# A change to a kernel

A Trainium2 kernel in raw Bass for eight cores. Each change is traced through the code before it is run; then its result is given, and at the end why.

## The inputs

From the reference program:

~~~python
D_MODEL = 1024
BATCH = 1
SEQ = 512
DEPTH = 1
MLA_HEADS = 8
MLA_NOPE = 64
MLA_ROPE = 32
MLA_V = 64
MLA_Q_RANK = 384
MLA_KV_RANK = 256
RET_HEADS = 4
RET_DK = 64
RET_DV = 128
RET_CHUNK = 128
FF_DIM = 2816
Q_BLOCK = 128
ROPE_BASE = 10000.0
NORM_EPS = 1e-6
GN_EPS = 1e-6
IN_SIZES = (MLA_Q_RANK, MLA_KV_RANK, MLA_ROPE,
            RET_HEADS * RET_DK, RET_HEADS * RET_DK, RET_HEADS * RET_DV, RET_HEADS * RET_DV,
            D_MODEL, D_MODEL)
IN_WIDTH = sum(IN_SIZES)
kernel_name = "hybrid_mla_retention_gated_macaron"
_drawn_inputs = setup_inputs
def setup_inputs(seed: int = 0) -> dict:
    key = jax.random.key(seed)
    ks = jax.random.split(key, 24)
    f32 = jnp.float32
    def w(k, shape, fan_in):
        return jax.random.normal(k, (DEPTH,) + shape, f32) * (fan_in ** -0.5)
    def gain(k, n):
        return 1.0 + 0.02 * jax.random.normal(k, (DEPTH, n), f32)
    return {
        "x": jax.random.normal(ks[0], (BATCH, SEQ, D_MODEL), f32),
        "positions": jnp.broadcast_to(jnp.arange(SEQ, dtype=jnp.int32), (BATCH, SEQ)),
        "ffn1_pre_w": gain(ks[1], D_MODEL),
        "ffn1_w1": w(ks[2], (D_MODEL, 2 * FF_DIM), D_MODEL),
        "ffn1_w2": w(ks[3], (FF_DIM, D_MODEL), FF_DIM),
        "ffn1_post_w": gain(ks[4], D_MODEL),
        "mix_pre_w": gain(ks[5], D_MODEL),
        "w_in": w(ks[6], (D_MODEL, IN_WIDTH), D_MODEL),
        "mla_q_norm_w": gain(ks[7], MLA_Q_RANK),
        "mla_w_uq": w(ks[8], (MLA_Q_RANK, MLA_HEADS * (MLA_NOPE + MLA_ROPE)), MLA_Q_RANK),
        "mla_kv_norm_w": gain(ks[9], MLA_KV_RANK),
        "mla_w_ukv": w(ks[10], (MLA_KV_RANK, MLA_HEADS * (MLA_NOPE + MLA_V)), MLA_KV_RANK),
        "ret_gn_w": gain(ks[11], RET_HEADS * RET_DV),
        "w_branch_mla": w(ks[12], (MLA_HEADS * MLA_V, D_MODEL), MLA_HEADS * MLA_V),
        "w_branch_ret": w(ks[13], (RET_HEADS * RET_DV, D_MODEL), RET_HEADS * RET_DV),
        "w_out": w(ks[14], (D_MODEL, D_MODEL), D_MODEL),
        "mix_post_w": gain(ks[15], D_MODEL),
        "ffn2_pre_w": gain(ks[16], D_MODEL),
        "ffn2_w1": w(ks[17], (D_MODEL, 2 * FF_DIM), D_MODEL),
        "ffn2_w2": w(ks[18], (FF_DIM, D_MODEL), FF_DIM),
        "ffn2_post_w": gain(ks[19], D_MODEL),
    }
def setup_inputs(seed=0):
    import zlib
    import numpy as np
    out = dict(_drawn_inputs(seed))
    spreads = {}
    factors = {'ffn1_post_w': 3.93,
     'mla_q_norm_w': 8.0,
     'mla_kv_norm_w': 8.0,
     'ret_gn_w': 32.568,
     'mix_post_w': 11.041,
     'ffn2_pre_w': 19.289,
     'ffn2_post_w': 34.744}
    for name, (base, spread) in spreads.items():
        noise = np.random.default_rng([zlib.crc32(name.encode()), seed]).standard_normal(out[name].shape)
        drawn = base * np.exp(spread * noise) if base else spread * noise
        out[name] = __import__('jax').numpy.asarray(drawn.astype(out[name].dtype))
    for name, factor in factors.items():
        out[name] = (out[name] * factor).astype(out[name].dtype)
    return out
~~~

## The kernel

This version passes the check below. Parts that the changes do not touch are left out, as marked.

~~~python
import math
import concourse.bass as bass
from concourse import mybir
F32 = mybir.dt.float32
F32R = mybir.dt.float32r
I32 = mybir.dt.int32
ACT = mybir.ActivationFunctionType
ALU = mybir.AluOpType
AX = mybir.AxisListType
CORES = 8
P = 128
D = 1024
KD = D // P
T = 512
TB = T // P
OWN = T // CORES
FF = 2816
NJ = FF // P
PART = [8, 7, 7]
PART0 = [0, 8, 15]
QR, KVR = 384, 256
NQ, NKV = QR // P, KVR // P
HEADS, NOPE, ROPE, DV = 8, 64, 32, 64
DQK = NOPE + ROPE
RH, RDK, RDV = 4, 64, 128
EPS = 1e-6
ROPE_BASE = 10000.0
MASKED = -1e30
HALF = D // 2
HP = HEADS // 2
QUARTER = HALF // 2
BY_COLUMN = [half * HP + c for c in range(HP) for half in range(2)]
UNIT = KD * P
W1_UNITS, W2_UNITS = 2 * NJ, len(PART) * KD
RING = 4
HALVES = [slice(0, T // 2), slice(T // 2, T)]
KV_UNITS = ["ckv0", "ckv1", "kr", "rk0", "rk1", "rv0", "rv1", "rv2", "rv3", "kn", "v"]
UF1 = 0
UM = UF1 + W1_UNITS + W2_UNITS
U_END = UM + len(KV_UNITS)
UNIT_OF = {name: UM + i for i, name in enumerate(KV_UNITS)}
W1_COLS = [512, 512, 384]
W1_COL0 = [0, 512, 1024]
OWN_PRODUCTS = ([("cqrq", KD, QR + RH * RDK, 2), ("rg", KD, RH * RDV, 4), ("gm", KD, D, 2), ("gr", KD, D, 2),
                 ("uq", NQ, HEADS * P, 2), ("br", 4, D, 2), ("bm", 4, D, 2), ("wo", KD, D, 2)]
                + [(f"w1_{i}", KD, 4 * w, 1) for i, w in enumerate(W1_COLS)] + [("w2", NJ, D, 2)])
OWN_UNITS = [(name, k0, min(step, rows - k0), width) for name, rows, width, step in OWN_PRODUCTS
# ... lines 48 to 51 left out
OWN_SIZE = 2048
RQ = RH * RDK
CQ0 = (QR + RQ) // 2
EARLY_SLOTS, SLOTS = 8, 15
RING_SLOTS, LATENT_SLOT, KEY_SLOTS, INPUT_SLOTS = (8, 9, 10, 11), 12, (13, 14), (15, 16)
EARLY_UNITS = [u[0] for u in OWN_UNITS].index("br")
SLOT_ORDER = [12, 6, 7, 0, 1, 9, 11, 2, 3, 4, 5, 8, 10, 13, 14]
SLOT_OF = [INPUT_SLOTS[n - OWN_UNIT0["uq"]] if u[0] == "uq" else
           n % EARLY_SLOTS if n < EARLY_UNITS else SLOT_ORDER[(n - EARLY_UNITS) % SLOTS]
           for n, u in enumerate(OWN_UNITS)]
TURN_OF = [SLOT_OF[:n + 1].count(SLOT_OF[n]) for n in range(len(OWN_UNITS))]
PRE1, POST1, PREM, CKV = 0, 1, 3, 5
SPLIT = {POST1: 1}
CHUNKS = [KD, KD, 1, KD, KD, NKV]
FIRST_HALF = (POST1, PREM)
SQ0 = [sum(CHUNKS[:n]) for n in range(len(CHUNKS) + 1)]
AS_IT_IS = (CKV,)
# ... lines 69 to 75 left out
NCOLS = _at
BY_UNIT = ["ckv0", "ckv1", "kr", "rk0", "rk1", "rvb0", "rvb1", "rvb2", "rvb3"]
PRODUCTS = [("ckv0", 0, 1), ("ckv1", 1, 1), ("kr", 2, 1), ("rk0", 3, 1), ("rown", 5, 1), ("rk1", 4, 1), ("cqrq", 5, 1),
# ... lines 79 to 86 left out
BY_MADE = [name for name, _, _ in PRODUCTS if name not in BY_UNIT]
BANK = {name: bank for name, bank, _ in PRODUCTS}
MADE = {name: i + 1 for i, name in enumerate(BY_MADE)}
READ = {name: sum(r for _, b, r in PRODUCTS[:i + 1] if b == bank) for i, (name, bank, _) in enumerate(PRODUCTS)}
READERS = {name: r for name, _, r in PRODUCTS}
RELEASE, _count = [], 0
LAST_PART = {"bm": "bm1", "wo": "wo1", "w1_0": "u0", "w1_1": "u1", "w1_2": "u2", "w2": "f"}
# ... lines 94 to 99 left out
def pi_parts(n):
    rest, out = 2 * math.pi, []
    for i in range(n):
        step = 2.0 ** (-9 - 12 * i)
        part = math.floor(rest / step) * step if i < n - 1 else rest
        out.append(part)
        rest -= part
    return out
def build(nc, x, pos, wf1, wkv, wown, cols, consts, rows, mask, decay, out):
    top = [-(-nc.sbuf_base // 128) * 128]
    def at(name, shape, dt, offset):
        return nc.alloc_sbuf_tensor_at(name, shape, dt, offset=offset)
    def place(name, shape, dt):
        size = (math.prod(shape[1:]) * 4 + 31) // 32 * 32
        top[0] += size
        return at(name, shape, dt, top[0] - size)
# ... lines 116 to 119 left out
    raw, whi, wlo = ([at(f"{n}{s}", [P, UNIT], dt, raw_at + 4 * UNIT * (RING * i + lies[s])) for s in range(RING)]
                     for i, (n, dt) in enumerate((("raw", F32), ("whi", F32R), ("wlo", F32R))))
    xh_at = top[0]
    xh = place("xh", [P, KD, T], F32R)
    xl = place("xl", [P, KD, T], F32R)
    fo = at("fo", [P, KD, T], F32, xh_at)
    sq = [place(f"sq{s}", [P, T], F32) for s in range(2)]
    av = [place(f"av{s}", [P, T], F32) for s in range(2)]
    acc_at = top[0]
    acc = place("acc", [P, T], F32)
    rsb = place("rsb", [P, T], F32)
# ... lines 131 to 146 left out
    hres = at("hres", [P, KD, T], F32, u + 90112)
# ... lines 148 to 199 left out
    psum = nc.alloc_psum_tensor("psum", [P, 8, T], F32)
    COL, BC, SECOND = 6, 7, 3
    def g(name, i=0, rows=slice(0, P)):
        return gain[rows, COLS[name] + i:COLS[name] + i + 1]
    def gains(name, n):
        return gain[:, COLS[name]:COLS[name] + n]
    sems = ("blank_ready first0 first1 first_hi first_lo raw0 raw1 raw2 raw3 cols_landed cst_landed hi_ready "
            "lo_ready unit_used x0 x1 x2 x3 x4 x5 x6 x7 xh_ready xl_ready sq_ready acc_ready col_ready "
            "rms_ready rc_ready dg_ready bc_ready rsb_ready rscol_ready gs_ready silu_ready sgr_ready a_ready "
            "ah_ready al_ready f_copied fs_ready h_ready pos_landed preloaded half_done chain act_chain "
# ... lines 210 to 214 left out
    S = {n: nc.alloc_semaphore(n) for n in sems}
    def s3(e, lhs_hi, lhs_lo, rhs_hi, rhs_lo, dst, start, stop):
        e.matmul(dst, lhs_hi, rhs_hi, start=start, stop=False, skip_group_check=True)
        e.matmul(dst, lhs_hi, rhs_lo, start=False, stop=False, skip_group_check=True)
        return e.matmul(dst, lhs_lo, rhs_hi, start=False, stop=stop, skip_group_check=True)
    def bank_free(e, name):
        before = READ[name] - READERS[name]
        if before:
            e.wait_ge(S[f"bank{BANK[name]}_read"], before)
    def made(e, name):
        e.wait_ge(S["made"], MADE[name])
    def frees(ins, name):
        ins.then_inc(S[f"bank{BANK[name]}_read"], 1)
    def was_read(e, name):
        e.wait_ge(S[f"bank{BANK[name]}_read"], READ[name])
    def of(name, rows=slice(0, P), cols=slice(0, T)):
        return psum[rows, BANK[name], cols]
    A, B = slice(0, OWN), slice(OWN, P)
    def o_block(i, rows):
        return of(f"o{i}", rows, slice(0, 2 * P)).rearrange("p (c t) -> p c t", c=2)[:, :, rows]
    def load(e, src, n0):
        if n0 >= RING:
            e.wait_ge(S["lo_ready"], n0 - RING + 1)
        e.dma_start(raw[n0 % RING][:], src).then_inc(S[f"raw{n0 % RING}"], 16)
    def load_half(e, src, n0, half):
        cols = slice(UNIT // 2 * half, UNIT // 2 * (half + 1))
        e.dma_start(raw[n0][:, cols], src[:, cols]).then_inc(S[f"raw{n0}" if half else f"first{n0}"], 16)
    def split_hi_half(e, n0, half):
        cols = slice(UNIT // 2 * half, UNIT // 2 * (half + 1))
        e.wait_ge(S[f"raw{n0}" if half else f"first{n0}"], 16)
        e.activation(whi[n0][:, cols], raw[n0][:, cols], ACT.Copy).then_inc(S["hi_ready" if half else "first_hi"], 1)
    def split_lo_half(e, n0, half):
        cols = slice(UNIT // 2 * half, UNIT // 2 * (half + 1))
        e.wait_ge(S["hi_ready" if half else "first_hi"], n0 + 1)
        e.tensor_tensor(wlo[n0][:, cols], raw[n0][:, cols], whi[n0][:, cols].bitcast(F32),
                        ALU.subtract).then_inc(S["lo_ready" if half else "first_lo"], 1)
    def split_hi(e, n0):
        if n0 >= U_END:
            return
        e.wait_ge(S[f"raw{n0 % RING}"], 16 * (n0 // RING + 1))
        if n0 >= RING:
            e.wait_ge(S["unit_used"], n0 - RING + 1)
        e.activation(whi[n0 % RING][:], raw[n0 % RING][:], ACT.Copy).then_inc(S["hi_ready"], 1)
    def split_lo(e, n0):
        if n0 >= U_END:
            return
        e.wait_ge(S["hi_ready"], n0 + 1)
        e.tensor_tensor(wlo[n0 % RING][:], raw[n0 % RING][:], whi[n0 % RING][:].bitcast(F32),
                        ALU.subtract).then_inc(S["lo_ready"], 1)
    def tile(n0, k):
        return whi[n0 % RING][:, P * k:P * k + P], wlo[n0 % RING][:, P * k:P * k + P]
    def blocks_of(n):
        return (0, 1) if n in FIRST_HALF else (2, 3) if n - 1 in FIRST_HALF else range(TB)
    def tokens_of(n):
        return slice(P * blocks_of(n)[0], P * (blocks_of(n)[-1] + 1))
    BY_HALVES = (PREM, PREM + 1)
    def square_at(n, i):
        return (sq + av)[i % 4] if n in BY_HALVES else sq[(SQ0[n] + i) % 2]
    def square(e, n, i, src, cols=slice(0, T)):
        slots = 4 if n in BY_HALVES else 2
        if i >= slots:
            e.wait_ge(S["acc_ready"], AC0[n] + i - slots + 1)
        elif n:
            e.wait_ge(S["col_ready"], n - 1 if n == PREM + 1 else n)
        if i == 2 and n == PREM:
            e.wait_ge(S["al_ready"], NJ)
        e.activation(square_at(n, i)[:, cols], src, ACT.Square).then_inc(S["sq_ready"], 1)
    def accumulate(e, n, i):
        if i == CHUNKS[n] - 1 and n in AS_IT_IS:
            return
        e.wait_ge(S["sq_ready"], SQ0[n] + i + 1)
        t = slice(0, T) if n == POST1 and i < KD - SPLIT[n] else tokens_of(n)
        src = square_at(n, i)[:, t]
        if i == 0 and n - 1 != POST1:
            if n:
                e.wait_ge(S["col_ready"], n - 1 if n == PREM + 1 else n)
            e.tensor_copy(acc[:, t], src).then_inc(S["acc_ready"], 1)
        else:
            e.wait_ge(S["acc_ready"], AC0[n] + i)
            e.tensor_tensor(acc[:, t], acc[:, t], src, ALU.add).then_inc(S["acc_ready"], 1)
    def sum_columns(e, n):
        if n:
            e.wait_ge(S["rms_ready"], n)
        last_sq = square_at(n, CHUNKS[n] - 1)
        sources = [acc, last_sq] if n in AS_IT_IS else [acc]
        e.wait_ge(S["acc_ready"], AC0[n + 1])
        for b in blocks_of(n):
            for i, src in enumerate(sources):
                if src is last_sq and b == blocks_of(n)[0]:
                    e.wait_ge(S["sq_ready"], SQ0[n + 1])
                mm = e.matmul(psum[:, COL, b:b + 1], src[:, P * b:P * b + P], ones[:, 0:1],
                              start=i == 0, stop=i == len(sources) - 1)
        mm.then_inc(S["col_ready"], 1)
    def root(e, n, width, halve=False):
        e.wait_ge(S["col_ready"], n + 1)
        if n:
            e.wait_ge(S["rc_ready"], n)
        c = slice(blocks_of(n)[0], blocks_of(n)[-1] + 1)
        e.activation(rms[:, c], psum[:, COL, c], ACT.Sqrt, bias=g("eps4" if halve else "eps"),
                     scale=(4.0 if halve else 1.0) / width).then_inc(S["rms_ready"], 1)
    def invert(e, n):
        e.wait_ge(S["rms_ready"], n + 1)
        if n:
            e.wait_ge(S["dg_ready"], n)
        c = slice(blocks_of(n)[0], blocks_of(n)[-1] + 1)
        e.reciprocal(rcol[:, c], rms[:, c]).then_inc(S["rc_ready"], 1)
        e.wait_ge(S["rc_ready"], n + 1)
        if n:
            e.wait_ge(S["bc_ready"], n)
        shape = [P, c.stop - c.start, P]
        e.tensor_tensor(dg[:, c, :], ident[:, None, :].broadcast_to(shape), rcol[:, c, None].broadcast_to(shape),
                        ALU.mult).then_inc(S["dg_ready"], 1)
    def broadcast(e, n):
        e.wait_ge(S["dg_ready"], n + 1)
        if n == PREM:
            e.wait_ge(S["fs_ready"], KD)
        elif n in (POST1, PREM + 1, CKV):
            e.wait_ge(S["rsb_ready"], {POST1: 1, PREM + 1: 2, CKV: 3}[n])
        b = SECOND if n == POST1 + 1 else BC
        t = tokens_of(n)
        e.matmul(psum[:, b, t], ones, dg[:].rearrange("p b t -> p (b t)")[:, t], start=True,
                 stop=True).then_inc(S["bc_ready"], 1)
    preloads = [0]
    def preload(e, func):
        if preloads[0]:
            e.wait_ge(S["preloaded"], preloads[0])
        e.activation(unread[:], g("eps"), func).then_inc(S["preloaded"], 1)
        preloads[0] += 1
    def keep_rs(e, n):
        e.wait_ge(S["bc_ready"], n + 1)
        if n == PREM:
            e.wait_ge(S["al_ready"], NJ)
        t = tokens_of(n)
        e.activation(rsb[:, t], psum[:, BC, t], ACT.Copy).then_inc(S["rsb_ready"], 1)
    PRE = ("pre1", "prem")
    def entered(s, half, k):
        return k + 1 if s == 0 else KD + KD * half + k + 1
    def enter_act(e, s, k, half=0):
        t = HALVES[half] if s else slice(0, T)
        if s == 0:
            if k == 0:
                e.wait_ge(S["cols_landed"], 16)
            e.wait_ge(S[f"x{k}"], 16)
        else:
            e.wait_ge(S["h_ready"], KD * half + k + 1)
        e.activation(xh[:, k, t], hres[:, k, t], ACT.Copy, scale=g(PRE[s], k)).then_inc(S["xh_ready"], 1)
        if s and half:
            square(e, PREM + 1, k, hres[:, k, t], t)
    def enter_dve(e, s, k, half=0):
        t = HALVES[half] if s else slice(0, T)
        e.wait_ge(S["xh_ready"], entered(s, half, k))
        e.scalar_tensor_tensor(out=xl[:, k, t], in0=hres[:, k, t], scalar=g(PRE[s], k),
                               in1=xh[:, k, t].bitcast(F32), op0=ALU.mult, op1=ALU.subtract).then_inc(S["xl_ready"], 1)
    def last_out(e, half):
        t = HALVES[half]
        src = psum[:, 5 - half, t]
        square(e, POST1 + half, KD - 1 if half == 0 else 0, src, t)
        e.activation(fo[:, KD - 1, t], src, ACT.Copy, scale=g("post1", KD - 1)).then_inc(S["f_copied"], 1)
    SPLIT_AT = (1, 5)
    SUM_AT, CAST_AT = (1, 3), (4, 6)
    LAG = 2
    WARM_START = 28
    block = nc.Block()
    with block as block:
        @block.sync
        def _(sp):
            load_half(sp, wf1[0], 0, 0)
            sp.dma_start(gain[:], cols).then_inc(S["cols_landed"], 16)
            for k in range(KD):
                sp.dma_start(hres[:, k, :], x[:, k, :]).then_inc(S[f"x{k}"], 16)
                if k == 0:
                    load_half(sp, wf1[1], 1, 0)
                if k == KD // 2 - 1:
                    for n in range(2):
                        load_half(sp, wf1[n], n, 1)
            load(sp, wf1[2], 2)
            sp.dma_start(cst[:], consts).then_inc(S["cst_landed"], 16)
            load(sp, wf1[3], 3)
            sp.dma_start(posi[:], pos).then_inc(S["pos_landed"], 16)
            for n in range(RING, UM):
                load(sp, wf1[n], n)
            for n in range(UM, UM + RING):
                load(sp, wkv[n - UM], n)
            def own(n):
                name, _, rows_in, width = OWN_UNITS[n]
                slot = SLOT_OF[n]
                if TURN_OF[n] > 1:
                    done, value = RELEASE[max(m for m in range(n) if SLOT_OF[m] == slot)]
                    sp.wait_ge(S[done], value)
                elif slot < EARLY_SLOTS:
                    sp.wait_ge(S["unit_used"], UM - 2 + (slot >= 2) + (slot >= 3))
                elif slot in INPUT_SLOTS:
                    sp.wait_ge(S["unit_used"], UNIT_OF["rv1"] + 1)
                elif slot in KEY_SLOTS:
                    made(sp, "s3")
                elif slot == LATENT_SLOT:
                    sp.wait_ge(S["cnl_ready"], NKV)
                    sp.wait_ge(S["rqT_ready"], 2)
                elif slot in RING_SLOTS[::2]:
                    made(sp, "v3")
                else:
                    sp.wait_ge(S["unit_used"], UNIT_OF["rv3"] + 1)
                size = rows_in * width
                sp.dma_start(wring[slot][:, 0:size], wown[n][:, 0:size]).then_inc(S[f"own{slot}"], 16)
            before = {UM + RING: 4, UM + RING + 3: EARLY_SLOTS - 4}
            early = iter(range(EARLY_SLOTS))
            for n in range(UM + RING, U_END):
                for _ in range(before.get(n, 0)):
                    own(next(early))
                load(sp, wkv[n - UM], n)
            sp.dma_start(maskb[:], mask).then_inc(S["mask_landed"], 16)
            sp.wait_ge(S["sin_ready"], 4)
            sp.dma_start(dec[:], decay).then_inc(S["dec_landed"], 16)
            sp.dma_start(postm_row[:], rows[:, 0, :]).then_inc(S["postm_landed"], 16)
            for n in range(EARLY_SLOTS, len(OWN_UNITS)):
                own(n)
                if n == EARLY_UNITS:
                    sp.dma_start(post2_row[:], rows[:, 1, :]).then_inc(S["post2_landed"], 16)
            for i in range(2):
                part = slice(QUARTER * i, QUARTER * (i + 1))
                sp.wait_ge(S["fin_ready"], i + 1)
                sp.dma_start(out[:, part], fin[:, part]).then_inc(S["out_landed"], 16)
            sp.wait_ge(S["out_landed"], 2 * 16)
        @block.tensor
        def _(pe):
            def first_units(s, n0, banks):
                for half in range(2 if s else 1):
                    t = HALVES[half] if s else slice(0, T)
                    lags = [LAG if s and half == 0 and c == 2 else 0 for c in range(len(banks))]
                    for step in range(KD + max(lags)):
                        if step < KD:
                            pe.wait_ge(S["xl_ready"], entered(s, half, step))
                        for c, dst in enumerate(banks):
                            k = step - lags[c]
                            if not 0 <= k < KD:
                                continue
                            if s == 0 and k == 0:
                                pe.wait_ge(S["first_lo"], n0 + c + 1)
                            if k == (0 if s else KD // 2) and half == 0:
                                pe.wait_ge(S["lo_ready"], n0 + c + 1)
                            hi, lo = tile(n0 + c, k)
                            mm = s3(pe, hi, lo, xh[:, k, t], xl[:, k, t], psum[:, dst, t], k == 0, k == KD - 1)
                            if k == KD - 1 and (half or not s):
                                mm.then_inc(S["unit_used"], 1)
                        if s and step == SUM_AT[half]:
                            sum_columns(pe, (POST1 + 1, PREM)[half])
                        if s and step == CAST_AT[half]:
                            broadcast(pe, (POST1 + 1, PREM)[half])
            def unit8(n0, dst, ks=range(KD)):
                if ks[0] == 0:
                    pe.wait_ge(S["lo_ready"], n0 + 1)
                for k in ks:
                    hi, lo = tile(n0, k)
                    mm = s3(pe, hi, lo, xh[:, k, :], xl[:, k, :], dst, k == 0, k == KD - 1)
                if ks[-1] == KD - 1:
                    mm.then_inc(S["unit_used"], 1)
            pe.wait_ge(S["blank_ready"], 1)
            for _ in range(WARM_START):
                pe.matmul(psum[:, BC, 0:P], rsb[:, 0:P], rsb[:, 0:P], start=True, stop=True)
            first_units(0, 0, (0, 2))
            unit8(2, psum[:, 1, :])
            unit8(3, psum[:, 3, :], range(1))
            pe.wait_ge(S["cst_landed"], 16)
            sum_columns(pe, PRE1)
            unit8(3, psum[:, 3, :], range(1, 3))
            broadcast(pe, PRE1)
            unit8(3, psum[:, 3, :], range(3, KD))
            for j in range(2, NJ):
                for up, done in enumerate(("gs_ready", "a_ready")):
                    pe.wait_ge(S[done], j - 1)
                    unit8(2 * j + up, psum[:, j % 2 + 2 * up, :])
            nb = W1_UNITS
            for m in range(KD - 1):
                if m >= 2:
                    pe.wait_ge(S["sq_ready"], SQ0[POST1] + m - 1)
                for part, tiles_in in enumerate(PART):
                    n0 = nb + 3 * m + part
                    pe.wait_ge(S["lo_ready"], n0 + 1)
                    if m < 2:
                        pe.wait_ge(S["al_ready"], PART0[part] + tiles_in)
                    for k in range(tiles_in):
                        j = PART0[part] + k
                        hi, lo = tile(n0, k)
                        mm = s3(pe, hi, lo, ah[:, j, :], al[:, j, :], psum[:, 4 + m % 2, :], j == 0, j == NJ - 1)
                    mm.then_inc(S["unit_used"], 1)
            n0 = nb + 3 * (KD - 1)
            tiles_of = [(n0 + part, k, k == n - 1) for part, n in enumerate(PART) for k in range(n)]
            for half in range(2):
                t = HALVES[half]
                pe.wait_ge(S["sq_ready"], SQ0[POST1] + KD - 2 + half)
                for j, (n, k, last) in enumerate(tiles_of):
                    if k == 0:
                        pe.wait_ge(S["lo_ready"], n + 1)
                    hi, lo = tile(n, k)
                    mm = s3(pe, hi, lo, ah[:, j, t], al[:, j, t], psum[:, 5 - half, t], j == 0, j == NJ - 1)
                    if half and last:
                        mm.then_inc(S["unit_used"], 1)
                    if half and j == 3:
                        sum_columns(pe, POST1)
# ... lines 514 to 517 left out
            def project(name, ks=range(KD)):
                if ks[0] == 0:
                    bank_free(pe, name)
                unit8(UNIT_OF[name], of(name), ks)
            first_units(1, UM, (0, 1, 2))
            pe.wait_ge(S["fs_ready"], 2 * KD)
            project("rk0", range(2))
            sum_columns(pe, PREM + 1)
# ... lines 526 to 534 left out
            def ret_values(i):
                n0 = UNIT_OF[f"rv{i}"]
                pe.wait_ge(S["lo_ready"], n0 + 1)
                for b in range(TB):
                    if i == 0:
                        bank_free(pe, f"rvb{b}")
                    for kk in range(2):
# ... lines 542 to 544 left out
                        mm = s3(pe, xh[:, k, blk], xl[:, k, blk], whi[n0 % RING][:, w], wlo[n0 % RING][:, w],
                                of(f"rvb{b}"), k == 0, k == KD - 1)
                mm.then_inc(S["unit_used"], 1)
            def own_rows(name):
                for n in range(OWN_UNIT0[name], len(OWN_UNITS)):
                    unit, k0, rows_in, width = OWN_UNITS[n]
                    if unit != name:
                        return
                    pe.wait_ge(S[f"own{SLOT_OF[n]}"], 16 * TURN_OF[n])
                    for r in range(rows_in):
                        yield k0 + r, wring[SLOT_OF[n]], r * width, r == rows_in - 1
            def own_product(name, lhs, widths):
                bank_free(pe, name)
                total = OWN_PRODUCTS[[p[0] for p in OWN_PRODUCTS].index(name)][1]
                for k, w, col, last in own_rows(name):
                    for rows_out, c0, width in ((A, 0, widths[0]), (B, widths[0], widths[1])):
                        mm = pe.matmul(of(name, rows_out, slice(0, width)), lhs(k), w[:, col + c0:col + c0 + width],
                                       start=k == 0, stop=k == total - 1, skip_group_check=True)
                    if last and k < total - 1:
                        mm.then_inc(S["own_used"], 1)
                mm.then_inc(S["made"], 1)
            def turn(name, src, n):
                for c in range(n):
                    mm = pe.transpose(of(name, cols=slice(P * c, P * c + P)), src(c), ident)
                return mm
            def pair_sum(name, parts, ready, count):
                bank_free(pe, name)
                pe.wait_ge(S[ready], count)
                for i, col in enumerate(parts):
                    mm = pe.matmul(of(name, cols=slice(0, 1)), pair, col, start=i == 0, stop=i == len(parts) - 1)
                mm.then_inc(S["made"], 1)
# ... lines 576 to 659 left out
            def turn_probs(c):
                bank_free(pe, f"pT{c}")
                pe.wait_ge(S["prob_ready"], c + 1)
                turn(f"pT{c}", lambda b: sm[:, c, P * b:P * b + P], TB).then_inc(S["made"], 1)
            def attend(i):
                bank_free(pe, f"o{i}")
                for c in range(2 * i, 2 * i + 2):
                    was_read(pe, f"pT{c}")
                    for b in range(TB):
                        mm = pe.matmul(of(f"o{i}", cols=slice(P * (c % 2), P * (c % 2) + P)),
                                       vtok[:, b, P * c:P * c + P], pT[c // 2][:, c % 2, b, :], start=b == 0,
                                       stop=b == TB - 1, skip_group_check=True)
                mm.then_inc(S["made"], 1)
# ... lines 673 to 677 left out
            def half_columns(name, lhs, units, i, start=True, stop=True):
                for n, (k, w, col, _) in enumerate(units):
                    if name == "bm" and i == 0 and k % 2 == 0:
                        was_read(pe, f"o{k // 2}")
                    for c0, rows_out in ((QUARTER * i, A), (HALF + QUARTER * i, B)):
                        mm = pe.matmul(of(f"{name}{i}", rows_out, slice(0, QUARTER)), lhs(k),
                                       w[:, col + c0:col + c0 + QUARTER], start=start and n == 0,
                                       stop=stop and n == len(units) - 1, skip_group_check=True)
                return mm
# ... lines 687 to 690 left out
            def turn_half(name, src, i):
                bank_free(pe, name)
                for c in range(2):
                    at_col = QUARTER * i + P * c
                    mm = pe.transpose(of(name, cols=slice(P * c, P * c + P)), src[:, at_col:at_col + P], ident)
                mm.then_inc(S["made"], 1)
            units = list(own_rows("wo"))
            def mixer_out(part, i):
                was_read(pe, f"mT{part}")
                return half_columns("wo", lambda n: mT[:, BY_COLUMN[n] % HP, BY_COLUMN[n] // HP, :],
                                    units[HP * part:HP * part + HP], i, start=part == 0, stop=part == 1)
# ... lines 702 to 713 left out
            def keep_clock(n):
                for _ in range(n):
                    pe.matmul(of("g0", cols=slice(0, P)), ident, ident, start=True, stop=True)
# ... lines 717 to 723 left out
            def turn_act(i):
                bank_free(pe, f"aT{i}")
                was_read(pe, f"u{i}")
                c0 = W1_COL0[i]
                turn(f"aT{i}", lambda c: act2[:, c0 + P * c:c0 + P * c + P], W1_COLS[i] // P).then_inc(S["made"], 1)
# ... lines 729 to 761 left out
            pair_sum("ssf", [fss[:]], "f_square", 1)
        @block.scalar
        def _(act):
            split_hi_half(act, 0, 0)
            for k in range(KD):
                enter_act(act, 0, k)
                if k == 0:
                    split_hi_half(act, 1, 0)
                if k == KD // 2 - 1:
                    for n in range(2):
                        split_hi_half(act, n, 1)
            for k in range(KD):
                square(act, PRE1, k, hres[:, k, :])
                if k in SPLIT_AT:
                    split_hi(act, 2 + SPLIT_AT.index(k))
            preload(act, ACT.Sqrt)
            root(act, PRE1, D)
            preload(act, ACT.Silu)
            keep_rs(act, PRE1)
            for j in range(NJ):
                c = j % 2
                split_hi(act, 4 + 2 * j)
                act.wait_ge(S["gs_ready"], j + 1)
                act.activation(sq[c][:], sq[c][:], ACT.Silu).then_inc(S["silu_ready"], 1)
                split_hi(act, 5 + 2 * j)
                act.wait_ge(S["a_ready"], j + 1)
                act.activation(ah[:, j, :], av[c][:], ACT.Copy).then_inc(S["ah_ready"], 1)
            for m in range(KD - 1):
                u0 = W1_UNITS + 3 * m
                split_hi(act, u0 + 4)
                split_hi(act, u0 + 5)
                act.wait_ge(S["unit_used"], u0 + 3)
                src = psum[:, 4 + m % 2, :]
                act.activation(fo[:, m, :], src, ACT.Copy, scale=g("post1", m)).then_inc(S["f_copied"], 1)
                square(act, POST1, m, src)
                split_hi(act, u0 + 6)
# ... lines 798 to 801 left out
            for half in range(2):
                for k in range(KD):
# ... lines 804 to 812 left out
                    if k == 3:
                        act.wait_ge(S["unit_used"], UM)
                        last_out(act, 1)
                    if k == 7:
# ... lines 817 to 889 left out
            def exponent(c):
                act.wait_ge(S["max_ready"], c + 1)
                act.activation(sm[:, c, :], sm[:, c, :], ACT.Exp, bias=nmx[:, c:c + 1], scale=scale,
                               accum_out=lsum[:, c:c + 1]).then_inc(S["exp_ready"], 1)
            def normal(c):
                act.wait_ge(S["inv_ready"], c + 1)
                act.activation(sm[:, c, :], sm[:, c, :], ACT.Copy, scale=linv[:, c:c + 1]).then_inc(S["prob_ready"], 1)
# ... lines 897 to 908 left out
            def own_root(name, roots, bias, scale):
                made(act, name)
                frees(act.activation(roots[:], of(name, cols=slice(0, 1)), ACT.Sqrt, bias=g(bias), scale=scale), name)
# ... lines 912 to 926 left out
            def gate(i):
                made(act, f"g{i}")
                act.wait_ge(S["h2_factor"], 1)
                if i >= 2:
                    was_read(act, f"u{i - 2}")
                w = slice(0, W1_COLS[i])
                frees(act.activation(silu2[:, i % 2, w], of(f"g{i}", cols=w), ACT.Silu, scale=hrec[:]), f"g{i}")
            def turned(i):
                made(act, f"aT{i}")
                w = slice(0, W1_COLS[i])
                j0 = W1_COL0[i] // P
                frees(act.activation(aT[:, j0:j0 + W1_COLS[i] // P, :].rearrange("p j t -> p (j t)"),
                                     of(f"aT{i}", cols=w), ACT.Copy), f"aT{i}")
# ... lines 940 to 945 left out
            made(act, "f")
            act.activation(sq[0][:], of("f"), ACT.Square, accum_out=fss[:]).then_inc(S["f_square"], 1)
            own_root("ssf", frms, "eps4", 4.0 / D)
        @block.vector
        def _(dve):
            chain = [0]
            def link(ins):
                chain[0] += 1
                ins.then_inc(S["chain"], 1)
                dve.wait_ge(S["chain"], chain[0])
# ... lines 956 to 970 left out
                        link(dve.scalar_tensor_tensor(out=a, in0=src[:], scalar=-part * f, in1=a,
                                                      op0=ALU.mult, op1=ALU.add))
                link(dve.tensor_scalar(a, a, 3.1415925, -3.1415925, ALU.min, ALU.max))
            split_lo_half(dve, 0, 0)
            for k in range(KD):
                enter_dve(dve, 0, k)
                if k == 0:
                    split_lo_half(dve, 1, 0)
                if k == KD // 2 - 1:
                    for n in range(2):
                        split_lo_half(dve, n, 1)
            for k in range(KD):
                accumulate(dve, PRE1, k)
                if k in SPLIT_AT:
                    split_lo(dve, 2 + SPLIT_AT.index(k))
            invert(dve, PRE1)
            dve.wait_ge(S["rsb_ready"], 1)
            for j in range(NJ):
                c = j % 2
                dve.wait_ge(S["unit_used"], 2 * j + 1)
                if j >= 2:
                    dve.wait_ge(S["a_ready"], j - 1)
                dve.tensor_tensor(sq[c][:], psum[:, c, :], rsb[:], ALU.mult).then_inc(S["gs_ready"], 1)
                split_lo(dve, 4 + 2 * j)
                dve.wait_ge(S["sgr_ready"], j + 1)
                dve.wait_ge(S["unit_used"], 2 * j + 2)
                dve.tensor_tensor(av[c][:], psum[:, 2 + c, :], av[c][:], ALU.mult).then_inc(S["a_ready"], 1)
                split_lo(dve, 5 + 2 * j)
                dve.wait_ge(S["ah_ready"], j + 1)
                dve.tensor_tensor(al[:, j, :], av[c][:], ah[:, j, :].bitcast(F32), ALU.subtract).then_inc(S["al_ready"], 1)
            for m in range(KD - 1):
                u0 = W1_UNITS + 3 * m
# ... lines 1003 to 1010 left out
            for half in range(2):
                t = HALVES[half]
                for k in range(KD + 2):
# ... lines 1014 to 1020 left out
                    if k < KD:
                        dve.wait_ge(S["fs_ready"], KD * half + k + 1)
                        dve.tensor_tensor(hres[:, k, t], hres[:, k, t], fo[:, k, t], ALU.add).then_inc(S["h_ready"], 1)
                    if half == 0 and k == 4:
                        accumulate(dve, POST1 + 1, 0)
# ... lines 1026 to 1033 left out
            def used(name):
                dve.wait_ge(S["unit_used"], UNIT_OF[name] + 1)
# ... lines 1036 to 1141 left out
            def inverse(c):
                dve.wait_ge(S["exp_ready"], c + 1)
                dve.reciprocal(linv[:, c:c + 1], lsum[:, c:c + 1]).then_inc(S["inv_ready"], 1)
# ... lines 1145 to 1153 left out
            def probs_turned(c):
                made(dve, f"pT{c}")
                frees(dve.tensor_copy(pT[c // 2][:, c % 2, :, :].rearrange("p b t -> p (b t)"), of(f"pT{c}")), f"pT{c}")
# ... lines 1157 to 1221 left out
        def _(pool):
            pool.memset(rsb[:], 0.0).then_inc(S["blank_ready"], 1)
            pool.wait_ge(S["rsb_ready"], 1)
            for j in range(NJ):
                c = j % 2
                pool.wait_ge(S["silu_ready"], j + 1)
                if j >= 2:
                    pool.wait_ge(S["al_ready"], j - 1)
                pool.tensor_tensor(av[c][:], sq[c][:], rsb[:], ALU.mult).then_inc(S["sgr_ready"], 1)
            split_lo(pool, UM + 1)
            split_lo(pool, UM + 2)
            for k in range(2 * KD):
                accumulate(pool, PREM + k // KD, k % KD)
                if k == KD - 1:
                    pool.wait_ge(S["lo_ready"], UM + 3)
                    split_lo(pool, UM + 3)
            pool.wait_ge(S["h_ready"], 2 * KD)
            pool.tensor_copy(hown[:].rearrange("p c h t -> p h c t"),
                             hres[:, :, 0:OWN].rearrange("p (h c) t -> p h c t", h=2)).then_inc(S["ho_ready"], 1)
            pool.tensor_tensor(ho[:], hres[:, :, 0:OWN], gains("prem", KD)[:, :, None].broadcast_to([P, KD, OWN]),
                               ALU.mult).then_inc(S["ho_ready"], 1)
            for n in range(UM + 4, U_END):
                split_lo(pool, n)
            pool.wait_ge(S["lo_ready"], U_END)
            made(pool, "uq")
            pool.wait_ge(S["kr_ready"], 1)
            pool.tensor_copy(kall[64:96, :, :], kr[64:96, None, :].broadcast_to([32, HEADS, T])
                             ).then_inc(S["kr_spread"], 1)
def kernel(**inputs):
# ... lines 1251 to 1254 left out
    def tiles(m, col_lists):
        t = m.reshape(-1, P, m.shape[1])
        return [np.ascontiguousarray(t[:, :, c].transpose(1, 0, 2).reshape(P, -1)) for c in col_lists]
    def ffn_units(w1, w2):
        order = []
        for j in range(NJ):
            order += [np.arange(P * j, P * j + P), FF + np.arange(P * j, P * j + P)]
        units = np.zeros((W1_UNITS + W2_UNITS, P, UNIT), w1.dtype)
        units[:W1_UNITS] = tiles(w1, order)
        for part, (k0, n) in enumerate(zip(PART0, PART)):
            units[W1_UNITS + part::len(PART), :, :n * P] = tiles(
                w2[P * k0:P * (k0 + n)], [np.arange(P * m, P * m + P) for m in range(KD)])
        return units
    w_in, uq, ukv = w["w_in"][0], w["mla_w_uq"][0], w["mla_w_ukv"][0]
    at = np.cumsum([0, QR, KVR, ROPE, RH * RDK, RH * RDK, RH * RDV, RH * RDV, D, D])
    half = ROPE // 2
    paired = [h for c in range(HP) for h in (c, c + HP)]
    def kv_unit(name):
        kind, i = name.rstrip("0123456789"), int(name[len(name.rstrip("0123456789")):] or 0)
        if kind in ("ckv", "rk"):
            return tiles(w_in, [at[{"ckv": 1, "rk": 4}[kind]] + P * i + np.arange(P)])[0]
        if kind == "kr":
            r = at[2] + np.arange(ROPE)
            return tiles(w_in, [np.concatenate([at[2] - 64 + np.arange(64), r, r[half:], r[:half]])])[0]
        if kind == "rv":
            return tiles(w_in[2 * P * i:2 * P * (i + 1)], [at[5] + np.arange(T)])[0]
        if kind == "kn":
            return tiles(ukv, [np.concatenate([(NOPE + DV) * h + np.arange(NOPE) for h in range(HEADS)])])[0]
        return tiles(ukv, [np.concatenate([(NOPE + DV) * h + NOPE + np.arange(DV) for h in paired])])[0]
# ... lines 1284 to 1299 left out
    cols = np.zeros((P, NCOLS), np.float32)
# ... lines 1301 to 1317 left out
    for core in range(CORES):
# ... lines 1319 to 1321 left out
        mask = np.tile(np.where(lag >= 0, 0.0, MASKED), (2, 1))
# ... lines 1323 to 1330 left out
    args = [nc.dram_tensor(n, in_maps[0][n].shape, mybir.dt.from_np(in_maps[0][n].dtype), kind="ExternalInput").ap()
            for n in ("x_t", "pos_b", "w_ffn1", "w_kv", "w_own", "cols", "consts", "rows", "mask", "decay")]
    args.append(nc.dram_tensor("out_tok", (P, HALF), F32, kind="ExternalOutput").ap())
# ... lines 1334 to 1338 left out
~~~

## The check

Each version is built for the chip and then run in the instruction-level simulator with its race detector on. The run must end, and the outputs must be finite and agree with the reference within bounds. A version can fail by a data race, a semaphore race, a deadlock, NaN or inf, wrong values, a read of memory that it has not written, or a refusal by the build. The simulator fills memory that was never written with NaN and refuses most reads of bytes that still belong to an earlier tile.

## Change 1, to the kernel above

~~~diff
--- before.py
+++ after.py
@@ -203,7 +203,7 @@
         return gain[rows, COLS[name] + i:COLS[name] + i + 1]
     def gains(name, n):
         return gain[:, COLS[name]:COLS[name] + n]
-    sems = ("blank_ready first0 first1 first_hi first_lo raw0 raw1 raw2 raw3 cols_landed cst_landed hi_ready "
+    sems = ("blank_ready first0 first1 first2 first3 first_hi first_lo raw0 raw1 raw2 raw3 cols_landed cst_landed hi_ready "
             "lo_ready unit_used x0 x1 x2 x3 x4 x5 x6 x7 xh_ready xl_ready sq_ready acc_ready col_ready "
             "rms_ready rc_ready dg_ready bc_ready rsb_ready rscol_ready gs_ready silu_ready sgr_ready a_ready "
             "ah_ready al_ready f_copied fs_ready h_ready pos_landed preloaded half_done chain act_chain "
@@ -236,18 +236,18 @@
         if n0 >= RING:
             e.wait_ge(S["lo_ready"], n0 - RING + 1)
         e.dma_start(raw[n0 % RING][:], src).then_inc(S[f"raw{n0 % RING}"], 16)
-    def load_half(e, src, n0, half):
-        cols = slice(UNIT // 2 * half, UNIT // 2 * (half + 1))
-        e.dma_start(raw[n0][:, cols], src[:, cols]).then_inc(S[f"raw{n0}" if half else f"first{n0}"], 16)
-    def split_hi_half(e, n0, half):
-        cols = slice(UNIT // 2 * half, UNIT // 2 * (half + 1))
-        e.wait_ge(S[f"raw{n0}" if half else f"first{n0}"], 16)
-        e.activation(whi[n0][:, cols], raw[n0][:, cols], ACT.Copy).then_inc(S["hi_ready" if half else "first_hi"], 1)
-    def split_lo_half(e, n0, half):
-        cols = slice(UNIT // 2 * half, UNIT // 2 * (half + 1))
-        e.wait_ge(S["hi_ready" if half else "first_hi"], n0 + 1)
-        e.tensor_tensor(wlo[n0][:, cols], raw[n0][:, cols], whi[n0][:, cols].bitcast(F32),
-                        ALU.subtract).then_inc(S["lo_ready" if half else "first_lo"], 1)
+    def piece(ring, k):
+        return ring[k // 2][:, RING * P * (k % 2):RING * P * (k % 2 + 1)]
+    def load_piece(e, k):
+        e.dma_start(piece(raw, k), wf1[k // 2][:, RING * P * (k % 2):RING * P * (k % 2 + 1)]).then_inc(
+            S[f"raw{k // 2}" if k % 2 else f"first{k // 2}"], 16)
+    def piece_hi(e, k):
+        e.wait_ge(S[f"raw{k // 2}" if k % 2 else f"first{k // 2}"], 16)
+        e.activation(piece(whi, k), piece(raw, k), ACT.Copy).then_inc(S["hi_ready" if k % 2 else "first_hi"], 1)
+    def piece_lo(e, k):
+        e.wait_ge(S["hi_ready" if k % 2 else "first_hi"], k // 2 + 1)
+        e.tensor_tensor(piece(wlo, k), piece(raw, k), piece(whi, k).bitcast(F32),
+                        ALU.subtract).then_inc(S["lo_ready" if k % 2 else "first_lo"], 1)
     def split_hi(e, n0):
         if n0 >= U_END:
             return
@@ -370,7 +370,8 @@
         src = psum[:, 5 - half, t]
         square(e, POST1 + half, KD - 1 if half == 0 else 0, src, t)
         e.activation(fo[:, KD - 1, t], src, ACT.Copy, scale=g("post1", KD - 1)).then_inc(S["f_copied"], 1)
-    SPLIT_AT = (1, 5)
+    def W1_BANK(j, up):
+        return 4 + up if j == 2 else j % 2 + 2 * up
     SUM_AT, CAST_AT = (1, 3), (4, 6)
     LAG = 2
     WARM_START = 28
@@ -378,18 +379,13 @@
     with block as block:
         @block.sync
         def _(sp):
-            load_half(sp, wf1[0], 0, 0)
+            load_piece(sp, 0)
             sp.dma_start(gain[:], cols).then_inc(S["cols_landed"], 16)
             for k in range(KD):
+                if k:
+                    load_piece(sp, k)
                 sp.dma_start(hres[:, k, :], x[:, k, :]).then_inc(S[f"x{k}"], 16)
-                if k == 0:
-                    load_half(sp, wf1[1], 1, 0)
-                if k == KD // 2 - 1:
-                    for n in range(2):
-                        load_half(sp, wf1[n], n, 1)
-            load(sp, wf1[2], 2)
             sp.dma_start(cst[:], consts).then_inc(S["cst_landed"], 16)
-            load(sp, wf1[3], 3)
             sp.dma_start(posi[:], pos).then_inc(S["pos_landed"], 16)
             for n in range(RING, UM):
                 load(sp, wf1[n], n)
@@ -437,28 +433,36 @@
             sp.wait_ge(S["out_landed"], 2 * 16)
         @block.tensor
         def _(pe):
-            def first_units(s, n0, banks):
-                for half in range(2 if s else 1):
-                    t = HALVES[half] if s else slice(0, T)
-                    lags = [LAG if s and half == 0 and c == 2 else 0 for c in range(len(banks))]
+            def first_units():
+                for k in range(KD):
+                    pe.wait_ge(S["lo_ready" if k % 2 else "first_lo"], k // 2 + 1)
+                    pe.wait_ge(S["xl_ready"], entered(0, 0, k))
+                    for c, dst in enumerate((0, 2, 1, 3)):
+                        w = slice(P * c, P * c + P)
+                        mm = s3(pe, piece(whi, k)[:, w], piece(wlo, k)[:, w], xh[:, k, :], xl[:, k, :],
+                                psum[:, dst, :], k == 0, k == KD - 1)
+                    if k % 2:
+                        mm.then_inc(S["unit_used"], 1)
+            def mixer_units(n0, banks):
+                for half in range(2):
+                    t = HALVES[half]
+                    lags = [LAG if half == 0 and c == 2 else 0 for c in range(len(banks))]
                     for step in range(KD + max(lags)):
                         if step < KD:
-                            pe.wait_ge(S["xl_ready"], entered(s, half, step))
+                            pe.wait_ge(S["xl_ready"], entered(1, half, step))
                         for c, dst in enumerate(banks):
                             k = step - lags[c]
                             if not 0 <= k < KD:
                                 continue
-                            if s == 0 and k == 0:
-                                pe.wait_ge(S["first_lo"], n0 + c + 1)
-                            if k == (0 if s else KD // 2) and half == 0:
+                            if k == 0 and half == 0:
                                 pe.wait_ge(S["lo_ready"], n0 + c + 1)
                             hi, lo = tile(n0 + c, k)
                             mm = s3(pe, hi, lo, xh[:, k, t], xl[:, k, t], psum[:, dst, t], k == 0, k == KD - 1)
-                            if k == KD - 1 and (half or not s):
+                            if k == KD - 1 and half:
                                 mm.then_inc(S["unit_used"], 1)
-                        if s and step == SUM_AT[half]:
+                        if step == SUM_AT[half]:
                             sum_columns(pe, (POST1 + 1, PREM)[half])
-                        if s and step == CAST_AT[half]:
+                        if step == CAST_AT[half]:
                             broadcast(pe, (POST1 + 1, PREM)[half])
             def unit8(n0, dst, ks=range(KD)):
                 if ks[0] == 0:
@@ -471,18 +475,17 @@
             pe.wait_ge(S["blank_ready"], 1)
             for _ in range(WARM_START):
                 pe.matmul(psum[:, BC, 0:P], rsb[:, 0:P], rsb[:, 0:P], start=True, stop=True)
-            first_units(0, 0, (0, 2))
-            unit8(2, psum[:, 1, :])
-            unit8(3, psum[:, 3, :], range(1))
+            first_units()
             pe.wait_ge(S["cst_landed"], 16)
             sum_columns(pe, PRE1)
-            unit8(3, psum[:, 3, :], range(1, 3))
+            unit8(4, psum[:, W1_BANK(2, 0), :], range(4))
             broadcast(pe, PRE1)
-            unit8(3, psum[:, 3, :], range(3, KD))
-            for j in range(2, NJ):
+            unit8(4, psum[:, W1_BANK(2, 0), :], range(4, KD))
+            unit8(5, psum[:, W1_BANK(2, 1), :])
+            for j in range(3, NJ):
                 for up, done in enumerate(("gs_ready", "a_ready")):
                     pe.wait_ge(S[done], j - 1)
-                    unit8(2 * j + up, psum[:, j % 2 + 2 * up, :])
+                    unit8(2 * j + up, psum[:, W1_BANK(j, up), :])
             nb = W1_UNITS
             for m in range(KD - 1):
                 if m >= 2:
@@ -519,7 +522,7 @@
                 if ks[0] == 0:
                     bank_free(pe, name)
                 unit8(UNIT_OF[name], of(name), ks)
-            first_units(1, UM, (0, 1, 2))
+            mixer_units(UM, (0, 1, 2))
             pe.wait_ge(S["fs_ready"], 2 * KD)
             project("rk0", range(2))
             sum_columns(pe, PREM + 1)
@@ -762,28 +765,27 @@
             pair_sum("ssf", [fss[:]], "f_square", 1)
         @block.scalar
         def _(act):
-            split_hi_half(act, 0, 0)
             for k in range(KD):
+                piece_hi(act, k)
                 enter_act(act, 0, k)
-                if k == 0:
-                    split_hi_half(act, 1, 0)
-                if k == KD // 2 - 1:
-                    for n in range(2):
-                        split_hi_half(act, n, 1)
-            for k in range(KD):
-                square(act, PRE1, k, hres[:, k, :])
-                if k in SPLIT_AT:
-                    split_hi(act, 2 + SPLIT_AT.index(k))
+                if k:
+                    square(act, PRE1, k - 1, hres[:, k - 1, :])
+                if k == 5:
+                    split_hi(act, RING)
+            square(act, PRE1, KD - 1, hres[:, KD - 1, :])
+            split_hi(act, RING + 1)
             preload(act, ACT.Sqrt)
             root(act, PRE1, D)
             preload(act, ACT.Silu)
             keep_rs(act, PRE1)
             for j in range(NJ):
                 c = j % 2
-                split_hi(act, 4 + 2 * j)
+                if j:
+                    split_hi(act, 4 + 2 * j)
                 act.wait_ge(S["gs_ready"], j + 1)
                 act.activation(sq[c][:], sq[c][:], ACT.Silu).then_inc(S["silu_ready"], 1)
-                split_hi(act, 5 + 2 * j)
+                if j:
+                    split_hi(act, 5 + 2 * j)
                 act.wait_ge(S["a_ready"], j + 1)
                 act.activation(ah[:, j, :], av[c][:], ACT.Copy).then_inc(S["ah_ready"], 1)
             for m in range(KD - 1):
@@ -971,31 +973,31 @@
                         link(dve.scalar_tensor_tensor(out=a, in0=src[:], scalar=-part * f, in1=a,
                                                       op0=ALU.mult, op1=ALU.add))
                 link(dve.tensor_scalar(a, a, 3.1415925, -3.1415925, ALU.min, ALU.max))
-            split_lo_half(dve, 0, 0)
             for k in range(KD):
+                piece_lo(dve, k)
                 enter_dve(dve, 0, k)
-                if k == 0:
-                    split_lo_half(dve, 1, 0)
-                if k == KD // 2 - 1:
-                    for n in range(2):
-                        split_lo_half(dve, n, 1)
-            for k in range(KD):
+                if k > 1:
+                    accumulate(dve, PRE1, k - 2)
+                if k == 6:
+                    split_lo(dve, RING)
+            for k in range(KD - 2, KD):
                 accumulate(dve, PRE1, k)
-                if k in SPLIT_AT:
-                    split_lo(dve, 2 + SPLIT_AT.index(k))
+            split_lo(dve, RING + 1)
             invert(dve, PRE1)
             dve.wait_ge(S["rsb_ready"], 1)
             for j in range(NJ):
                 c = j % 2
-                dve.wait_ge(S["unit_used"], 2 * j + 1)
+                dve.wait_ge(S["unit_used"], max(RING, 2 * j + 1))
                 if j >= 2:
                     dve.wait_ge(S["a_ready"], j - 1)
-                dve.tensor_tensor(sq[c][:], psum[:, c, :], rsb[:], ALU.mult).then_inc(S["gs_ready"], 1)
-                split_lo(dve, 4 + 2 * j)
+                dve.tensor_tensor(sq[c][:], psum[:, W1_BANK(j, 0), :], rsb[:], ALU.mult).then_inc(S["gs_ready"], 1)
+                if j:
+                    split_lo(dve, 4 + 2 * j)
                 dve.wait_ge(S["sgr_ready"], j + 1)
-                dve.wait_ge(S["unit_used"], 2 * j + 2)
-                dve.tensor_tensor(av[c][:], psum[:, 2 + c, :], av[c][:], ALU.mult).then_inc(S["a_ready"], 1)
-                split_lo(dve, 5 + 2 * j)
+                dve.wait_ge(S["unit_used"], max(RING, 2 * j + 2))
+                dve.tensor_tensor(av[c][:], psum[:, W1_BANK(j, 1), :], av[c][:], ALU.mult).then_inc(S["a_ready"], 1)
+                if j:
+                    split_lo(dve, 5 + 2 * j)
                 dve.wait_ge(S["ah_ready"], j + 1)
                 dve.tensor_tensor(al[:, j, :], av[c][:], ah[:, j, :].bitcast(F32), ALU.subtract).then_inc(S["al_ready"], 1)
             for m in range(KD - 1):
@@ -1261,6 +1263,7 @@
             order += [np.arange(P * j, P * j + P), FF + np.arange(P * j, P * j + P)]
         units = np.zeros((W1_UNITS + W2_UNITS, P, UNIT), w1.dtype)
         units[:W1_UNITS] = tiles(w1, order)
+        units[:RING] = units[:RING].reshape(RING, P, KD, P).transpose(1, 2, 0, 3).reshape(P, RING, UNIT).transpose(1, 0, 2)
         for part, (k0, n) in enumerate(zip(PART0, PART)):
             units[W1_UNITS + part::len(PART), :, :n * P] = tiles(
                 w2[P * k0:P * (k0 + n)], [np.arange(P * m, P * m + P) for m in range(KD)])
~~~

### Trace

1. The diff, hunk by hunk.
   - `sems`: adds `first2`, `first3`.
   - Half helpers become `piece`, `load_piece`, `piece_hi`, `piece_lo` over `raw/whi/wlo[0..3]`, using `first0..3`, `raw0..3`, `first_hi`, `hi_ready`, `first_lo`, `lo_ready`.
   - `W1_BANK` replaces `SPLIT_AT`: j=2 goes to PSUM banks 4 and 5.
   - Sync: eight pieces interleaved with `x`; the separate loads of units 2 and 3 go.
   - Tensor: `first_units()` covers four units at once; `mixer_units` keeps the s=1 path; the j=2 units run before the loop.
   - Scalar: pieces, entries and squares interleaved; `split_hi(4)` at k=5, `split_hi(5)` after the loop.
   - Vector: pieces, entries and accumulates interleaved; `split_lo(4)` at k=6, `split_lo(5)` after the loop; bank reads through `W1_BANK`.
   - Host: `units[:RING]` permuted.

2. Host layout. `units[:4]` is (4,128,1024), seen as (4,P,8,P), transposed to (P,8,4,P), reshaped to (P,4,1024) and returned as (4,P,1024). Row chunk k then holds the four units' tiles side by side, 512 columns wide. Chunk k sits in unit k//2 at 512*(k%2), exactly what `piece` slices. Tile c of a piece is unit c. The banks (0,2,1,3) for c=0..3 are gate 0, up 0, gate 1, up 1, matching `j % 2 + 2 * up`. The layout agrees.

3. Loads and raw counts. Piece 0 adds 16 to `first0`, piece 1 adds 16 to `raw0`, up to piece 7 on `raw3`. Unit 4 brings `raw0` to 32, which `split_hi(4)` asks for (16*(4//4+1)). Each semaphore's first wait is for the full 16. Counts agree.

4. Scalar order and `hi_ready`. By hand: piece 1 gives 1, piece 3 gives 2, piece 5 gives 3. At k=5, after `square(4)`, `split_hi(act, RING)` gives 4. Only at k=7 does `piece_hi(7)` give 5. So unit 4 takes the number that used to mean unit 3. Question: does `piece_lo(7)`, which waits `hi_ready` >= 4, read `whi[3]` too early? On Vector, `split_lo(dve, RING)` at k=6 stands ahead of it and waits `hi_ready` >= 5, hence on `piece_hi(7)`. The early read is closed by that wait.

5. Can those waits lock? Vector at k=6 has done `accumulate(4)` before it waits for 5, so `acc_ready` is 5. Scalar at k=6 does `square(5)`, needing `acc_ready` >= 4. Scalar at k=7 does `piece_hi(7)`, needing only the DMA. `split_hi(4)` needs `unit_used` >= 1, given by the PE after k=1, which needs `lo_ready` >= 1 and `xl_ready` >= 2. Unit 4's load needs `lo_ready` >= 1. No cycle exists.

6. `lo_ready` by hand: pieces 1, 3, 5 give 1, 2, 3. `split_lo(4)` at k=6 gives 4. `piece_lo(7)`, the next Vector instruction, gives 5. `split_lo(5)` gives 6. Every consumer of value 4 needs a look.

7. Consumer one: the PE at k=7 waits `lo_ready` >= 4, which unit 4 can meet. The next line waits `xl_ready` >= 8, and `enter_dve(7)` follows `piece_lo(7)` on Vector. The Trainium skill's TensorE page calls that queue strict FIFO, so `wlo[3]` is complete. `unit8(4)` waits for 5, and `split_lo(4)` came earlier. Both close.

8. Consumer two: Sync. `load` says `e.wait_ge(S["lo_ready"], n0 - RING + 1)`, then writes `raw[n0 % RING]`.
   - n=4 waits 1: `piece_lo(1)` has finished with `raw[0]`, and piece 0 came before it.
   - n=5 waits 2: `piece_lo(3)` has finished with `raw[1]`.
   - n=6 waits 3: `piece_lo(5)` has finished with `raw[2]`.
   - n=7 waits 4 and writes all 1024 columns of `raw[3]`.

   Value 4 comes from `split_lo(4)`, which reads `raw[0]`. The last reader of `raw[3]`, `piece_lo(7)`, reads `raw[3][:, 512:1024]` and is still to start. Could anything else order that DMA behind it? Sync before it waits only for `lo_ready` 1, 2, 3; the loads of `cst` and `pos` wait for nothing. `piece_hi(7)` is covered, since `split_lo(4)` waited for `hi_ready` 5, but `piece_lo(7)` has no edge to the load. Its other completion edges are `lo_ready` 5 and later `xl_ready` 8, which Sync has not waited on. The DMA write and the Vector read of `raw[3]` are unordered.

9. Is the pair reached on every schedule? The counts come from program order on one queue: `split_lo(4)` always precedes `piece_lo(7)`. So 4 always means unit 4, and the load is always released without waiting for `piece_lo(7)`. DMA latency of about 2 µs may let the read win in time, leaving correct values, but nothing orders the accesses.

10. Load 8 waits 5 and writes `raw[0]`, whose reader `split_lo(4)` is done. Load 9 waits 6 = `split_lo(5)`. From there the numbering is right again, so only unit 7's load is exposed.

11. `unit_used`: the PE adds one at k=1, 3, 5, 7, so value r+1 means `whi[r]` and `wlo[r]` are used. `split_hi(4)` waits 1, `split_hi(5)` waits 2, each for the right ring slot. Vector at j=0 and 1 waits `max(RING, ...)` = 4, so the accumulations in banks 0 to 3 are finished.

12. Banks 4 and 5: j=2 writes them first, with no earlier user in the printed lines. Vector reads them at j=2 with `unit_used` 5 and 6. The first w2 product in bank 4 waits `al_ready` >= 8, far later. j=3 waits `gs_ready` >= 2 and `a_ready` >= 2, so banks 1 and 3 have been read; j=4 waits 3, covering the j=1 and j=0 readers as well. COL 6 and BC 7 stay separate.

13. `mixer_units`: the old s=1 condition was k == 0 with half == 0, and the new one is equal. Later splits resume at j=1 with units 6 and 7, so no unit is skipped or repeated.

14. Weighing. Layout, banks, hang and PE waits close. The open fault is unit 7's load into `raw[3]`, released by unit 4's `lo_ready` increment while `piece_lo(7)` has yet to read it. It follows from program order and is present on every schedule. The forecast is a data race in SBUF reported by the detector. Wrong values would rank behind it, since they need the DMA to land first.

Verdict before the run: it fails with a data race (chance of passing: 5 in 100).

### Result

The version failed with a data race.

~~~text
RaceCondition: Single-core race (core 0)
WRITE(raw3_53) without proper synchronization with prior op READ(raw3_53) which is DVE instruction #21, but this WRITE is only synchronized with DVE instructions through #20. The current op is SDMA packets on HWDGE queue of SP (qSPDynamicHW) engines 0,1,2,3,4,5,6,7,8,9,10,11,12,13,14,15 (#22 on engine 0).
Prior Instruction I-3917 : DVE TensorTensor wait:S[hi_ready]>=4 out=[dt.float32r@wlo3_61_set+512:[[1024, 128], [1, 512]]] in=[dt.float32@raw3_53_set+512:[[1024, 128], [1, 512]], dt.float32@whi3_57_set+512:[[1024, 128], [1, 512]]] op=AluOpType.subtract  update:S[lo_ready]++1
Current Instruction I-198 :  SP DMACopy wait:S[lo_ready]>=4 out=[dt.float32@raw3_53_set:[[1024, 128], [1, 1024]]] in=[dt.float32@w_ffn1_set+917504:[[1024, 128], [1, 1024]]] queue=qSPDynamicHW mode=Copy oob_is_err=True cce_op=AluOpType.bypass single_packet=False ant_dge_precooked=True  update:S[raw3]+=16
~~~

## Trying a fix

Step 8 found this: DVE #21 is `piece_lo(7)`, whose `lo_ready` increment is the fifth, while #20, `split_lo(4)`, supplies the 4 that I-198, unit 7's load, awaits. The repair numbers piece 7 before unit 4 in both `lo_ready` and `hi_ready`, so both unit-4 splits move.

~~~diff
--- before.py
+++ after.py
@@ -771,5 +771,5 @@
                 if k:
                     square(act, PRE1, k - 1, hres[:, k - 1, :])
-                if k == 5:
+                if k == KD - 1:
                     split_hi(act, RING)
             square(act, PRE1, KD - 1, hres[:, KD - 1, :])
@@ -979,5 +979,5 @@
                 if k > 1:
                     accumulate(dve, PRE1, k - 2)
-                if k == 6:
+                if k == KD - 1:
                     split_lo(dve, RING)
             for k in range(KD - 2, KD):
~~~

Value 4 of `hi_ready` and of `lo_ready` now comes from piece 7, and 5 from unit 4, so unit 7's load follows the last read of `raw[3]`. Moving only the Vector split would have let `piece_lo(7)` read `whi[3]` early. The new order could lock, but before `split_hi(4)` Scalar needs `acc_ready` 5, which `accumulate(4)` gives at k=6, and `unit_used` 1 from the early pieces. A fault in left-out lines remains the main risk. Chance of passing: 90 in 100.

The patched version passed the check.

The run bears out the new numbering: the reported race is gone, no lock appeared and the values agree. It does not test the Scalar hunk apart from the Vector one, and the patched version was not run on a chip. The patch cures the fault and keeps the pieces, the banks and the host layout. It gives up only the early place of unit 4's two splits, ahead of piece 7.

## Why change 1 failed

The deciding rule comes from the ring's own code. `e.wait_ge(S["lo_ready"], n0 - RING + 1)` is a wait on a bare count, and it protects a slot only if the increment that supplies the count implies that the last read of that slot has finished. Before the change unit 3 was split before unit 4 on both Scalar and Vector, so a count of 4 meant unit 3.

On a chip nothing holds the DMA behind that read, so corrupted low parts in `wlo[3][:, 512:1024]`, which in the new layout is row chunk 7 of all four first units, are possible; not run there.

The trace in hindsight. The forecast was right, and by the reported cause. Steps 6 and 8 decided it, and both hold.

The conclusion of step 7 rests on Vector finishing in order: `xl_ready` 8 comes from `enter_dve(7)`, which is queued after `piece_lo(7)`. The detector counts that way ("synchronized with DVE instructions through #20"), and the patched version leans on the same order: unit 4's load into `raw[0]` waits only for `lo_ready` 1 from `piece_lo(1)`, which covers the read by `piece_lo(0)` through queue order alone.

The failing run stops at the `raw3` pair, so it does not settle that PE read. In the patched version `lo_ready` 4 is `piece_lo(7)` itself.

To carry over. When a change inserts an increment of a shared counting semaphore among others, renumber the increments in program order and check, for every waiter whose threshold was derived from a unit number, which instruction now supplies that value and which slot it has finished with.
